# Final norm and output stage folded into the last round of the second FFN, with its buffers moved and its semaphores recounted

A Trainium2 kernel in raw Bass, reviewed for correctness before it was run.

## The reference

~~~python
import math
import jax, jax.numpy as jnp
from jax import lax
import numpy as np
D_MODEL = 1024
BATCH = 1
SEQ = 1024
DEPTH = 1
DEC_BATCH = 1
DEC_SEQ = 512
PAST_LEN = 128
D_FF = 2816
N_HEADS_A = 8
N_KV_A = 2
HEAD_DIM_A = 64
GROUP_A = N_HEADS_A // N_KV_A
WINDOW = 128
BLOCK = 128
N_HEADS_B = 8
Q_LORA = 256
KV_LORA = 128
NOPE_B = 64
ROPE_B = 32
QK_DIM_B = NOPE_B + ROPE_B
V_DIM_B = 64
ROPE_THETA = 10000.0
EPS = 1e-6
A_Q = N_HEADS_A * HEAD_DIM_A
A_KV = N_KV_A * HEAD_DIM_A
IN_WIDTH = A_Q + 2 * A_KV + Q_LORA + KV_LORA + ROPE_B
MIX_WIDTH = N_HEADS_A * HEAD_DIM_A + N_HEADS_B * V_DIM_B
N_MOD = 9
kernel_name = "hymba_swa_mla_macaron_adaln_encoder"
def rmsnorm(x, g):
    xf = x.astype(jnp.float32)
    y = xf * lax.rsqrt(jnp.mean(xf * xf, axis=-1, keepdims=True) + EPS)
    return (y * g.astype(jnp.float32)).astype(x.dtype)
def modulate(h, shift, scale):
    return h * (1 + scale[:, None, :]) + shift[:, None, :]
def rope(x):
    S, d = x.shape[1], x.shape[-1]
    pos = jnp.arange(S, dtype=jnp.float32)
    inv = ROPE_THETA ** (-jnp.arange(0, d, 2, dtype=jnp.float32) / d)
    ang = pos[:, None] * inv[None, :]
    cos = jnp.cos(ang)[None, :, None, :]
    sin = jnp.sin(ang)[None, :, None, :]
    xf = x.astype(jnp.float32)
    x1, x2 = xf[..., : d // 2], xf[..., d // 2:]
    out = jnp.concatenate([x1 * cos - x2 * sin, x2 * cos + x1 * sin], axis=-1)
    return out.astype(x.dtype)
def swiglu(h, wg, wu, wd):
    return (jax.nn.silu(h @ wg) * (h @ wu)) @ wd
def window_attention(q, k, v, sink):
    B, S, H, d = q.shape
    nb = S // BLOCK
    qb = q.reshape(B, nb, BLOCK, N_KV_A, GROUP_A, d)
    pad = ((0, 0), (BLOCK, BLOCK), (0, 0), (0, 0))
    kp = jnp.pad(k, pad).reshape(B, nb + 2, BLOCK, N_KV_A, d)
    vp = jnp.pad(v, pad).reshape(B, nb + 2, BLOCK, N_KV_A, d)
    kw = jnp.concatenate([kp[:, :-2], kp[:, 1:-1], kp[:, 2:]], axis=2)
    vw = jnp.concatenate([vp[:, :-2], vp[:, 1:-1], vp[:, 2:]], axis=2)
    s = jnp.einsum('bnqhgd,bnjhd->bnhgqj', qb, kw).astype(jnp.float32) / math.sqrt(d)
    qi = jnp.arange(BLOCK)[:, None]
    kj = jnp.arange(3 * BLOCK)[None, :]
    band = jnp.abs(kj - BLOCK - qi) <= WINDOW
    kpos = jnp.arange(nb)[:, None] * BLOCK + jnp.arange(3 * BLOCK)[None, :] - BLOCK
    inside = (kpos >= 0) & (kpos < S)
    mask = band[None, :, :] & inside[:, None, :]
    s = jnp.where(mask[None, :, None, None, :, :], s, -1e30)
    sk = sink.astype(jnp.float32).reshape(N_KV_A, GROUP_A)[None, None, :, :, None, None]
    m = jnp.maximum(jnp.max(s, axis=-1, keepdims=True), sk)
    p = jnp.exp(s - m)
    p = p / (jnp.sum(p, axis=-1, keepdims=True) + jnp.exp(sk - m))
    o = jnp.einsum('bnhgqj,bnjhd->bnqhgd', p.astype(v.dtype), vw)
    return o.reshape(B, S, H * d)
def dense_attention(q, k, v):
    B, S, H, dq = q.shape
    nb = S // BLOCK
    qb = q.reshape(B, nb, BLOCK, H, dq).transpose(1, 0, 2, 3, 4)
    scale = 1.0 / math.sqrt(dq)
    def one(qblk):
        s = jnp.einsum('bqhd,bkhd->bhqk', qblk, k).astype(jnp.float32) * scale
        p = jax.nn.softmax(s, axis=-1)
        return jnp.einsum('bhqk,bkhd->bqhd', p.astype(v.dtype), v)
    o = lax.map(one, qb)
    return o.transpose(1, 0, 2, 3, 4).reshape(B, S, H * v.shape[-1])
def token_mixing(h, w_in, swa_q_norm, swa_k_norm, swa_sink, mla_q_lora_norm, mla_w_uq,
                 mla_kv_lora_norm, mla_w_ukv, mla_q_norm, mla_k_norm, w_out):
    B, S, _ = h.shape
    z = h @ w_in
    cuts = np.cumsum([A_Q, A_KV, A_KV, Q_LORA, KV_LORA]).tolist()
    qa, ka, va, cq, ckv, kr = jnp.split(z, cuts, axis=-1)
    qa = rope(rmsnorm(qa.reshape(B, S, N_HEADS_A, HEAD_DIM_A), swa_q_norm))
    ka = rope(rmsnorm(ka.reshape(B, S, N_KV_A, HEAD_DIM_A), swa_k_norm))
    va = va.reshape(B, S, N_KV_A, HEAD_DIM_A)
    oa = window_attention(qa, ka, va, swa_sink)
    qb = (rmsnorm(cq, mla_q_lora_norm) @ mla_w_uq).reshape(B, S, N_HEADS_B, QK_DIM_B)
    kv = (rmsnorm(ckv, mla_kv_lora_norm) @ mla_w_ukv).reshape(B, S, N_HEADS_B, NOPE_B + V_DIM_B)
    k_nope, vb = kv[..., :NOPE_B], kv[..., NOPE_B:]
    k_rope = jnp.broadcast_to(kr[:, :, None, :], (B, S, N_HEADS_B, ROPE_B))
    kb = jnp.concatenate([k_nope, k_rope], axis=-1)
    qb = rmsnorm(qb, mla_q_norm)
    kb = rmsnorm(kb, mla_k_norm)
    qb = jnp.concatenate([qb[..., :NOPE_B], rope(qb[..., NOPE_B:])], axis=-1)
    kb = jnp.concatenate([kb[..., :NOPE_B], rope(kb[..., NOPE_B:])], axis=-1)
    ob = dense_attention(qb, kb, vb)
    return jnp.concatenate([oa, ob], axis=-1) @ w_out
def setup_inputs(seed: int = 0) -> dict:
    key = jax.random.key(seed)
    ks = jax.random.split(key, 32)
    f32 = jnp.float32
    def nrm(k, shape, std):
        return jax.random.normal(k, shape, f32) * std
    def gain(k, dim):
        return 1.0 + 0.02 * jax.random.normal(k, (DEPTH, dim), f32)
    L = DEPTH
    return {
        "x_prompt": nrm(ks[0], (BATCH, SEQ, D_MODEL), 1.0),
        "x_sample": nrm(ks[1], (DEC_BATCH, DEC_SEQ, D_MODEL), 1.0),
        "c_prompt": nrm(ks[2], (BATCH, D_MODEL), 1.0),
        "c_sample": nrm(ks[3], (DEC_BATCH, D_MODEL), 1.0),
        "ada_w": nrm(ks[4], (L, D_MODEL, N_MOD * D_MODEL), D_MODEL ** -0.5),
        "ada_b": nrm(ks[5], (L, N_MOD * D_MODEL), 0.02),
        "ffn1_norm": gain(ks[6], D_MODEL),
        "ffn1_wg": nrm(ks[7], (L, D_MODEL, D_FF), D_MODEL ** -0.5),
        "ffn1_wu": nrm(ks[8], (L, D_MODEL, D_FF), D_MODEL ** -0.5),
        "ffn1_wd": nrm(ks[9], (L, D_FF, D_MODEL), D_FF ** -0.5),
        "mix_norm": gain(ks[10], D_MODEL),
        "w_in": nrm(ks[11], (L, D_MODEL, IN_WIDTH), D_MODEL ** -0.5),
        "swa_q_norm": gain(ks[12], HEAD_DIM_A),
        "swa_k_norm": gain(ks[13], HEAD_DIM_A),
        "swa_sink": nrm(ks[14], (L, N_HEADS_A), 0.5),
        "mla_q_lora_norm": gain(ks[15], Q_LORA),
        "mla_w_uq": nrm(ks[16], (L, Q_LORA, N_HEADS_B * QK_DIM_B), Q_LORA ** -0.5),
        "mla_kv_lora_norm": gain(ks[17], KV_LORA),
        "mla_w_ukv": nrm(ks[18], (L, KV_LORA, N_HEADS_B * (NOPE_B + V_DIM_B)), KV_LORA ** -0.5),
        "mla_q_norm": gain(ks[19], QK_DIM_B),
        "mla_k_norm": gain(ks[20], QK_DIM_B),
        "w_out": nrm(ks[21], (L, MIX_WIDTH, D_MODEL), MIX_WIDTH ** -0.5),
        "ffn2_norm": gain(ks[22], D_MODEL),
        "ffn2_wg": nrm(ks[23], (L, D_MODEL, D_FF), D_MODEL ** -0.5),
        "ffn2_wu": nrm(ks[24], (L, D_MODEL, D_FF), D_MODEL ** -0.5),
        "ffn2_wd": nrm(ks[25], (L, D_FF, D_MODEL), D_FF ** -0.5),
        "final_norm": gain(ks[26], D_MODEL),
    }
def reference(x_prompt, x_sample, c_prompt, c_sample, ada_w, ada_b, ffn1_norm, ffn1_wg, ffn1_wu,
              ffn1_wd, mix_norm, w_in, swa_q_norm, swa_k_norm, swa_sink, mla_q_lora_norm, mla_w_uq,
              mla_kv_lora_norm, mla_w_ukv, mla_q_norm, mla_k_norm, w_out, ffn2_norm, ffn2_wg,
              ffn2_wu, ffn2_wd, final_norm):
    def trunk(x, c):
        for l in range(DEPTH):
            mod = jax.nn.silu(c) @ ada_w[l] + ada_b[l]
            sh1, sc1, g1, sh2, sc2, g2, sh3, sc3, g3 = jnp.split(mod, N_MOD, axis=-1)
            h = modulate(rmsnorm(x, ffn1_norm[l]), sh1, sc1)
            x = x + 0.5 * g1[:, None, :] * swiglu(h, ffn1_wg[l], ffn1_wu[l], ffn1_wd[l])
            h = modulate(rmsnorm(x, mix_norm[l]), sh2, sc2)
            y = token_mixing(h, w_in[l], swa_q_norm[l], swa_k_norm[l], swa_sink[l],
                             mla_q_lora_norm[l], mla_w_uq[l], mla_kv_lora_norm[l], mla_w_ukv[l],
                             mla_q_norm[l], mla_k_norm[l], w_out[l])
            x = x + g2[:, None, :] * y
            h = modulate(rmsnorm(x, ffn2_norm[l]), sh3, sc3)
            x = x + 0.5 * g3[:, None, :] * swiglu(h, ffn2_wg[l], ffn2_wu[l], ffn2_wd[l])
            x = rmsnorm(x, final_norm[l])
        return x
    y_prompt = trunk(x_prompt, c_prompt)
    y_sample = trunk(x_sample, c_sample)
    return (y_prompt, y_sample)
_drawn_inputs = setup_inputs
def setup_inputs(seed=0):
    import zlib
    import numpy as np
    out = dict(_drawn_inputs(seed))
    spreads = {}
    factors = {'ffn1_norm': 6.682,
     'mix_norm': 8.0,
     'swa_q_norm': 8.0,
     'swa_k_norm': 8.0,
     'swa_sink': 8.0,
     'mla_q_lora_norm': 8.0,
     'mla_kv_lora_norm': 8.0,
     'mla_q_norm': 8.0,
     'mla_k_norm': 8.0,
     'ffn2_norm': 7.522,
     'final_norm': 2.823}
    for name, (base, spread) in spreads.items():
        noise = np.random.default_rng([zlib.crc32(name.encode()), seed]).standard_normal(out[name].shape)
        drawn = base * np.exp(spread * noise) if base else spread * noise
        out[name] = __import__('jax').numpy.asarray(drawn.astype(out[name].dtype))
    for name, factor in factors.items():
        out[name] = (out[name] * factor).astype(out[name].dtype)
    return out
~~~

## The kernel before

This version passed the check below.

Parts that the change does not touch are left out, as marked.

~~~python
from contextlib import ExitStack
import concourse.bass as bass
import numpy as np
from concourse import mybir
F32 = mybir.dt.float32
F32R = mybir.dt.float32r
BF16 = mybir.dt.bfloat16
ALU = mybir.AluOpType
ACT = mybir.ActivationFunctionType
AX_X = mybir.AxisListType.X
P = 128
D = 1024
KD = D // P
S_PROMPT, S_SAMPLE = 1024, 512
TOK = S_PROMPT + S_SAMPLE
CH = 512
NCH = TOK // CH
NT = TOK // P
TPC = CH // P
F = 2816
FT = F // P
N_MOD = 9
NJ = N_MOD * KD
EPS = 1e-6
HA, KVA, DA = 8, 2, 64
HB, NOPE, ROPE, VB = 8, 64, 32, 64
QKB = NOPE + ROPE
QL, KVL = 256, 128
W_IN = HA * DA + 2 * KVA * DA + QL + KVL + ROPE
SH1, SC1, G1, SH2, SC2, G2, SH3, SC3, G3 = range(N_MOD)
ROW_G = NJ
ROW_QL = ROW_G + 3 * KD
ROW_KVL = ROW_QL + QL // P
ROW_QN = ROW_KVL + 1
ROW_KN = ROW_QN + 1
ROW_C = ROW_KN + 1
NROW = ROW_C + 2 * KD
QR, PR, MR = 4, 3, 5
AR = 3
ADA_FIRST = 3 * KD
ADA_ITS = 8
ADA_PER = (NJ - ADA_FIRST) // ADA_ITS
ADA_AT = (1, 2, 3, 7, 8, 9)
def build(nc, io):
    with ExitStack() as ctx:
        def sem(name):
            return ctx.enter_context(nc.semaphore(name))
        def sb(scope, name, shape, dt=F32):
            return scope.enter_context(nc.sbuf_tensor(name, shape, dt))
        PS = ctx.enter_context(nc.psum_tensor("PS", [P, 8, 512], F32))
        ident = sb(ctx, "ident", [P, P])
        ones = sb(ctx, "ones", [P, P])
        eps_col = sb(ctx, "eps_col", [P, 3])
        par = sb(ctx, "par", [P, NROW])
        mod = sb(ctx, "mod", [P, NJ, NCH])
        by_block = mod[:, :, :].rearrange("p (b r k) c -> p b r k c", b=3, r=3)
        hscale, hgate = by_block[:, :, 1, :, :], by_block[:, :, 2, :, :]
        y_st = sb(ctx, "y_st", [P, 2, 2])
        silu_c = sb(ctx, "silu_c", [P, KD, 2])
        XT = sb(ctx, "XT", [P, KD, TOK])
        def placed(offset, items):
            with ExitStack() as e:
                if offset:
                    e.enter_context(nc.sbuf_tensor(f"pad_{items[0][0]}", [P, offset // 4], F32))
                return [e.enter_context(nc.sbuf_tensor(name, shape, dt)) for name, shape, dt in items]
        s0 = ExitStack()
        ada_w_sb = sb(s0, "ada_w_sb", [P, 2, KD, NCH, CH])
        s0.close()
        sH = ExitStack()
        H_hi = sb(sH, "H_hi", [P, KD, TOK], F32R)
        H_lo = sb(sH, "H_lo", [P, KD, TOK], F32R)
        s1 = ExitStack()
        XR = 4
        x_in = sb(s1, "x_in", [P, XR, D])
        s1.close()
        sW = ExitStack()
        W_hi = sb(sW, "W_hi", [P, 3, KD * P], F32R)
        W_lo = sb(sW, "W_lo", [P, 3, KD * P], F32R)
# ... lines 79 to 83 left out
        ada_row = sb(s2, "ada_row", [2, 2, CH])
        x_sq = sb(s2, "x_sq", [P, 4, CH])
        rstd = sb(s2, "rstd", [P, NCH, CH])
        xn = sb(s2, "xn", [P, 2, CH])
        s2.close()
        s3 = ExitStack()
        hid_hi = sb(s3, "hid_hi", [P, 2, TOK], F32R)
        s3t = ExitStack()
        hid_g = sb(s3t, "hid_g", [P, 2, TOK])
        s3t.close()
        hid_lo = sb(s3, "hid_lo", [P, 2, TOK], F32R)
        s3.close()
        s4 = ExitStack()
        x_out = sb(s4, "x_out", [P, 2, KD, P])
        y_sb = sb(s4, "y_sb", [P, 2, D])
        y_sq = sb(s4, "y_sq", [P, D])
        fgain = sb(s4, "fgain", [P, D])
        s4.close()
        sW.close()
        sA = ExitStack()
        q_ring = sb(sA, "q_ring", [P, QR, 2, CH], F32R)
        k_hi = sb(sA, "k_hi", [P, 2 * S_PROMPT], F32R)
        k_lo = sb(sA, "k_lo", [P, 2 * S_PROMPT], F32R)
        vv = sb(sA, "vv", [P, 2, S_PROMPT // P, 2, VB + 2])
        probs = sb(sA, "probs", [P, PR, CH])
        acc = sb(sA, "acc", [P, 2, CH])
        o_sb = sb(sA, "o_sb", [P, 2 * CH])
        mbuf = sb(sA, "mbuf", [P, MR, QKB + 8])
        esink = sb(sA, "esink", [P, MR, 4])
        rden = sb(sA, "rden", [P, 2, 4])
# ... lines 114 to 123 left out
        sb(sS, "o_swa_lo", [P, KD // 2, TOK], F32R)
        swa_v = sb(sS, "swa_v", [P, NT, KVA, DA + 2])
        sS.close()
        uq_hi, uq_lo, ukv_hi, ukv_lo, win_hi, win_lo = placed(0, [
            ("uq_hi", [P, 2, HB * QKB], F32R), ("uq_lo", [P, 2, HB * QKB], F32R),
            ("ukv_hi", [P, HB * (NOPE + VB)], F32R), ("ukv_lo", [P, HB * (NOPE + VB)], F32R),
            ("win_hi", [P, KD, W_IN], F32R), ("win_lo", [P, KD, W_IN], F32R)])
        uq_in, = placed(6144, [("uq_in", [P, 2, HB * QKB], F32)])
        ukv_in, = placed(16384, [("ukv_in", [P, HB * (NOPE + VB)], F32)])
        win_in, st, krs, krr, kr_t, kr_r = placed(58368, [
            ("win_in", [P, KD, W_IN], F32), ("st", [P, 32], F32), ("krs", [P, 16], F32), ("krr", [P, NT, ROPE], F32),
            ("kr_t", [P, ROPE], F32), ("kr_r", [P, ROPE], F32)])
        HW = 2 * KD * TOK * 4
        hn, qT_st, ht_hi, kT_st = placed(HW, [
            ("hn", [P, KD, P], F32), ("qT_st", [QKB, 2, HB, P], F32R), ("ht_hi", [P, KD, P], F32R),
            ("kT_st", [QKB, 2, HB, P], F32R)])
        rstd_m, gw_a, gw_b, rope_in, ropeb_in, tab_a, tab_bk, tab_bq, cT_hi, cT_lo = placed(HW + 24576, [
            ("rstd_m", [P, TOK], F32), ("gw_a", [P, 2, 2, DA], F32), ("gw_b", [P, 2, 2, ROPE], F32),
            ("rope_in", [P, 2 * DA + 2 * ROPE], F32), ("ropeb_in", [P, 2 * ROPE], F32),
            ("tab_a", [P, 2, 2, DA], F32), ("tab_bk", [P, 2, ROPE], F32), ("tab_bq", [P, 2, ROPE], F32),
            ("cT_hi", [P, 3, P], F32R), ("cT_lo", [P, 3, P], F32R)])
        z_sb, z_sq, sw_hl, qb_sb, kb_sb, vb_sb, ht_lo = placed(HW + 37888, [
            ("z_sb", [P, W_IN], F32), ("z_sq", [P, 5 * P], F32), ("sw_hl", [P, 2, 5 * P], F32R),
            ("qb_sb", [P, HB, QKB], F32), ("kb_sb", [P, HB, QKB], F32), ("vb_sb", [P, HB, VB + 2], F32),
            ("ht_lo", [P, KD, P], F32R)])
        m_sq = kb_sb
        x_sqm, = placed(HW + 37888, [("x_sqm", [P, 2, 2, TOK], F32)])
        scr_sw = nc.dram_tensor("scr_sw", (NT, P, 2, 5 * P), F32, kind="Internal").ap()
        scr_va = nc.dram_tensor("scr_va", (NT, P, KVA * DA), F32, kind="Internal").ap()
        scr_qb = nc.dram_tensor("scr_qb", (2, QKB, HB, TOK), F32, kind="Internal").ap()
        scr_kb = nc.dram_tensor("scr_kb", (2, QKB, HB, TOK), F32, kind="Internal").ap()
        scr_vb = nc.dram_tensor("scr_vb", (NT, P, HB * (VB + 2)), F32, kind="Internal").ap()
# ... lines 156 to 159 left out
        N_MW = len(mix_pieces)
        Z_COLS = ((0, 512), (512, 768), (768, W_IN))
# ... lines 162 to 208 left out
        class Steps:
# ... lines 210 to 215 left out
            def tick(self, step):
                assert self.steps[self.i % len(self.steps)] == step, (step, self.i)
                self.i += 1
                return self.sem, 1
        def start_counts(eng, owner):
            for s in Steps.made:
                if s.owner == owner:
# ... lines 223 to 250 left out
        att_set, ones_rows = sem("att_set"), sem("ones_rows")
        mw_landed = [sem(f"mw_landed{i}") for i in range(N_MW)]
        mw_hi_ready, mw_ready = sem("mw_hi_ready"), sem("mw_ready")
        rope_landed, ropeb_landed, gains_landed = sem("rope_landed"), sem("ropeb_landed"), sem("gains_landed")
        ones_set = sem("ones_set")
        va_written, sw_written, vb_written = sem("va_written"), sem("sw_written"), sem("vb_written")
        mq_written, mk_written = sem("mq_written"), sem("mk_written")
        att_consts, swa_landed = sem("att_consts"), sem("swa_landed")
        k_landed, v_landed = [sem(f"k_landed{i}") for i in range(6)], [sem(f"v_landed{i}") for i in range(2)]
        q_landed = [sem(f"q_landed{i}") for i in range(QR)]
        wo_landed = [sem(f"wo_landed{i}") for i in range(2)]
        wo_hi, wo_ready, wo_done, wo_added = sem("wo_hi"), sem("wo_ready"), sem("wo_done"), sem("wo_added")
        x_staged, y_turned, y_scaled, y_summed = sem("x_staged"), sem("y_turned"), sem("y_scaled"), sem("y_summed")
        y_root, y_rstd, fgain_landed = sem("y_root"), sem("y_rstd"), sem("fgain_landed")
        y_written = [sem(f"y_written{i}") for i in range(2)]
        block = ctx.enter_context(nc.Block())
        RS, WS, DS = 2, 3, 2
        NPAIR = FT // 2
        UNITS = 6
        PER_FFN = NPAIR * UNITS
        STEPS = NCH * 4 + NCH * KD
        def gu_step(f, it, n, c):
            return it * STEPS + (f * NPAIR * STEPS + STEPS + n * NCH + c + 1)
        def down_step(f, it, i):
            return it * STEPS + (f * NPAIR * STEPS + STEPS + 4 * NCH + i + 1)
        def pair_start(f, it):
            return it * STEPS + (f * NPAIR * STEPS + STEPS)
        def ffn_rounds(eng, f, body):
            if f == 1:
                with eng.Fori(0, NPAIR) as it:
                    body(it, False)
                return
            body(0, False)
            with eng.Fori(1, 1 + ADA_ITS) as it:
                body(it, True)
            for it in range(1 + ADA_ITS, NPAIR):
                body(it, False)
        def last_round(it):
            return isinstance(it, int) and it == NPAIR - 1
        def ada_unit(it, r):
            return it * ADA_PER + (r - ADA_PER)
        def ada_load(sp, it, r):
            for q in range(KD // 2):
                i = r * (KD // 2) + q
# ... lines 295 to 297 left out
        def ffn_loads(sp, f):
            wg, wu, wd = (io[f"ffn{f + 1}_{w}"][0] for w in ("wg", "wu", "wd"))
            wg = wg.rearrange("(k p) f -> p k f", p=P)
            wu = wu.rearrange("(k p) f -> p k f", p=P)
            def body(it, ada):
                for n in range(UNITS):
                    sp.wait_ge(w_ready, it * UNITS + (f * PER_FFN + n + 1))
# ... lines 305 to 317 left out
        def ffn_split_hi(act, f, it, n):
            act.wait_ge(raw_landed[n % RS], (it * (UNITS // RS) + (f * PER_FFN + n - n % RS) // RS + 1) * 16)
            act.wait_ge(ffn_steps, pair_start(f, it - 1) + 4 * NCH if n == 0 else
                        pair_start(f, it) + (0, 0, 0, NCH, 2 * NCH, 3 * NCH)[n])
            act.activation(W_hi[:, n % WS, :], raw[:, n % RS, :], ACT.Copy).then_inc(w_hi_ready, 1)
# ... lines 323 to 339 left out
        def ffn_split_lo(pool, f):
            base = f * PER_FFN
            def body(it, ada):
                for n in range(UNITS):
                    pool.wait_ge(w_hi_ready, it * UNITS + (base + n + 1))
                    pool.tensor_tensor(W_lo[:, n % WS, :], raw[:, n % RS, :], W_hi[:, n % WS, :].bitcast(F32),
                                       ALU.subtract).then_inc(w_ready, 1)
            ffn_rounds(pool, f, body)
        def three_pass(pe, out, w_hi, w_lo, m_hi, m_lo, first, last):
            pe.matmul(out, w_hi, m_hi, start=first, stop=False)
            pe.matmul(out, w_hi, m_lo, start=False, stop=False)
            return pe.matmul(out, w_lo, m_hi, start=False, stop=last)
        def ada_reduce(pe, it, r):
            if r == 0:
                pe.wait_ge(acc_done, it * (NCH * KD) + DS)
            pe.wait_ge(ada_chain, ada_unit(it, r) * KD + (KD + 2 * AR))
            for s in range(2):
# ... lines 357 to 359 left out
        def ffn_pe(pe, f):
            def body(it, ada):
                for n in range(4):
                    t, role = n // 2, n % 2
                    pe.wait_ge(w_ready, it * UNITS + (f * PER_FFN + n + 1 + RS))
                    for c in range(NCH):
# ... lines 366 to 368 left out
                        for k in range(KD):
                            col = slice(c * CH, (c + 1) * CH)
                            w = slice(k * P, (k + 1) * P)
                            mm = three_pass(pe, PS[:, 3 * role + c, :], W_hi[:, n % WS, w], W_lo[:, n % WS, w],
                                            H_hi[:, k, col], H_lo[:, k, col], k == 0, k == KD - 1)
                        mm.then_inc(ffn_steps, 1)
                        if ada and n * NCH + c in ADA_AT:
                            ada_reduce(pe, it, ADA_AT.index(n * NCH + c))
# ... lines 377 to 379 left out
                    pe.wait_ge(ada_mod_kept, it)
                for c in range(NCH):
                    pe.wait_ge(hid_ready, it * 6 + (f * FT * NCH + NCH + c + 1 + 3))
                    for m in range(KD):
                        i = c * KD + m
                        pe.wait_ge(acc_done, it * (NCH * KD) + (f * NPAIR * NCH * KD + i + 1))
                        for t in range(2):
                            w = slice(m * P, (m + 1) * P)
                            col = slice(c * CH, (c + 1) * CH)
                            mm = three_pass(pe, PS[:, 6 + i % DS, :], W_hi[:, 1 + t, w], W_lo[:, 1 + t, w],
                                            hid_hi[:, t, col], hid_lo[:, t, col], t == 0, t == 1)
                        mm.then_inc(ffn_steps, 1)
                    if f == 0 and last_round(it) and c > 0:
                        sums_pe(pe, 1, c - 1)
                if f == 0 and last_round(it):
                    sums_pe(pe, 1, NCH - 1)
            ffn_rounds(pe, f, body)
        def ffn_act(act, f):
            def body(it, ada):
                for n in range(4):
                    if f == 1 or n == 3 or not isinstance(it, int) or it > 0:
                        ffn_split_hi(act, f, it, n)
                for t in range(2):
                    for c in range(NCH + 1):
                        if c < NCH:
                            act.wait_ge(ffn_steps, gu_step(f, it, 2 * t, c))
                            act.activation(hid_g[:, t, c * CH:(c + 1) * CH], PS[:, c, :], ACT.Silu).then_inc(silu_done, 1)
                        if c > 0:
                            i = t * NCH + c - 1
                            act.wait_ge(prod_done, it * 6 + (f * FT * NCH + i + 1 + 3))
                            if i == 0:
                                act.wait_ge(ffn_steps, pair_start(f, it))
                            act.activation(hid_hi[:, t, (c - 1) * CH:c * CH], PS[:, 3 + c - 1, :],
                                           ACT.Copy).then_inc(hid_hi_done, 1)
# ... lines 414 to 432 left out
        def ffn_dve(dve, f):
            g = 2 * f
            def body(it, ada):
                for t in range(2):
                    for r in range(3 * t, 3 * t + 3) if ada else ():
                        ada_sum(dve, it, r)
                    for c in range(NCH):
                        i = t * NCH + c
                        dve.wait_ge(silu_done, it * 6 + (f * FT * NCH + i + 1 + 3))
                        dve.wait_ge(ffn_steps, gu_step(f, it, 2 * t + 1, c))
                        col = slice(c * CH, (c + 1) * CH)
                        dve.tensor_tensor(PS[:, 3 + c, :], hid_g[:, t, col], PS[:, 3 + c, :], ALU.mult).then_inc(prod_done, 1)
                        dve.wait_ge(hid_hi_done, it * 6 + (f * FT * NCH + i + 1))
                        dve.tensor_tensor(hid_lo[:, t, col], PS[:, 3 + c, :], hid_hi[:, t, col].bitcast(F32),
                                          ALU.subtract).then_inc(hid_ready, 1)
                        if ada and i == NCH:
                            ada_mods(dve, it)
                if f == 0 and last_round(it):
                    later_mods(dve)
                for i in range(NCH * KD):
                    c, m = i // KD, i % KD
                    dve.wait_ge(ffn_steps, down_step(f, it, i))
                    xt = XT[:, m, c * CH:(c + 1) * CH]
                    dve.scalar_tensor_tensor(out=xt, in0=PS[:, 6 + i % DS, :], scalar=hgate[:, g, m, c:c + 1], in1=xt,
                                             op0=ALU.mult, op1=ALU.add).then_inc(acc_done, 1)
                    if f == 0 and last_round(it):
                        if i == KD + 5:
                            pair_up(dve, 1, 0)
                        if i == 2 * KD + 3:
                            root_dve(dve, 1, 0)
                        if i == 2 * KD + 5:
                            pair_up(dve, 1, 1)
                if f == 0 and last_round(it):
                    root_dve(dve, 1, 1)
                    pair_up(dve, 1, 2)
                    root_dve(dve, 1, 2)
            ffn_rounds(dve, f, body)
        def later_mods(dve):
            dve.wait_ge(ada_mod_kept, ADA_ITS)
            for b in (1, 2):
                for c in range(NCH):
                    sc, g = (SC1, SC2, SC3)[b] * KD, (G1, G2, G3)[b] * KD
                    dve.scalar_tensor_tensor(out=hscale[:, b, :, c], in0=mod[:, sc:sc + KD, c], scalar=1.0,
                                             in1=par[:, ROW_G + b * KD:ROW_G + (b + 1) * KD],
                                             op0=ALU.add, op1=ALU.mult)
# ... lines 478 to 480 left out
        NPP = KD // 2
# ... lines 482 to 488 left out
        def sums_act(act, b, c):
            i, col = b * NCH + c, slice(c * CH, (c + 1) * CH)
            if b == 1:
                act.wait_ge(acc_done, DS + (NPAIR - 1) * NCH * KD + (c + 1) * KD)
            for j, k in enumerate((4, 5, 6, 7, 0, 1, 2, 3)):
                if b == 0 and j == 4:
                    act.wait_ge(x_kept_v, 2 + TPC * (c + 1))
                act.wait_ge(sq_used, i * NPP + j // 2 + 1)
                act.activation(sq_slot(i, j), XT[:, k, col], ACT.Square).then_inc(sq_ready, 1)
        def pair_up(eng, b, c):
            i = b * NCH + c
            for p in range(NPP):
                eng.wait_ge(sq_ready, i * KD + 2 * p + 2)
                eng.tensor_tensor(sq_slot(i, 2 * p), sq_slot(i, 2 * p), sq_slot(i, 2 * p + 1), ALU.add).then_inc(sq_paired, 1)
        def root_act(act, b, c):
            i = b * NCH + c
            act.wait_ge(sq_used, i * NPP + (NPP + 2))
            act.activation(rstd_of(i), PS[:, (6, 5, 6)[b], :], ACT.Sqrt, bias=eps_col[:, 0:1],
                           scale=1.0 / D).then_inc(root_ready, 1)
        def sums_pe(pe, b, c):
            i = b * NCH + c
# ... lines 510 to 514 left out
        def root_dve(dve, b, c):
            i = b * NCH + c
            dve.wait_ge(root_ready, i + 2)
            dve.reciprocal(rstd_of(i), rstd_of(i)).then_inc(rstd_ready, 1)
        def apply_act(act, f, c):
            i, col = f * NCH + c, slice(c * CH, (c + 1) * CH)
            for k in range(KD):
                act.wait_ge(xn_ready, i * KD + (k + 1))
                act.activation(H_hi[:, k, col], xn[:, k % 2, :], ACT.Identity,
                               bias=mod[:, (SH1, SH3)[f] * KD + k, c:c + 1]).then_inc(hi_ready, 1)
        def apply_dve(dve, f, c):
            i, col = f * NCH + c, slice(c * CH, (c + 1) * CH)
# ... lines 527 to 559 left out
        def start_loads(sp):
            sp.wait_ge(consts_set, 1)
            for src, r0, nr, w in row_plan:
                sp.dma_start(rows[r0:r0 + nr, 0:w], src).then_inc(rows_landed, 16)
            sp.dma_start(ident[:, :], io["ident"]).then_inc(consts_landed, 16)
            for t in range(NT):
                x, r = (io["x_prompt"], t * P) if t < S_PROMPT // P else (io["x_sample"], t * P - S_PROMPT)
# ... lines 567 to 602 left out
        def start_pe(pe):
# ... lines 604 to 608 left out
            pe.wait_ge(consts_landed, 16)
            pe.transpose(PS[:, 4, 0:NROW], rows[0:NROW, :], ident[0:NROW, 0:NROW]).then_inc(par_psum, 1)
            x_turn(pe, 0)
            x_turn(pe, 1)
# ... lines 613 to 637 left out
        def start_act(act):
# ... lines 639 to 659 left out
            apply_act(act, 0, 0)
            act.wait_ge(x_turned, NT + 2)
            ffn_split_hi(act, 0, 0, 0)
            ffn_split_hi(act, 0, 0, 1)
# ... lines 664 to 718 left out
        def mix_weight_loads(sp):
            sp.wait_ge(ffn_steps, gu_step(0, NPAIR - 1, 3, NCH - 1))
            for i, (src, raw_, _, _) in enumerate(mix_pieces):
                sp.dma_start(raw_, src).then_inc(mw_landed[i], 16)
# ... lines 723 to 734 left out
        Z_PARTS = ((0, 3), (3, 6), (6, KD))
# ... lines 736 to 801 left out
        def act_z2(act, u):
# ... lines 803 to 808 left out
            act.wait_ge(aZ.sem, aZ.at(u, "c_squares"))
            act.activation(z_sq[:, 0:640], z_sb[:, 0:640], ACT.Square).then_inc(*aZ.tick("squares"))
            act.wait_ge(aZ.sem, aZ.at(u, "squares"))
            act.activation(st[:, 10:11], st[:, 10:11], ACT.Sqrt, bias=eps_col[:, 0:1], scale=1.0 / QL)
# ... lines 813 to 825 left out
        def act_m(act, u):
# ... lines 827 to 830 left out
            act.activation(q2, PS[:, 6:8, 0:384], ACT.Copy)
            act.activation(s2_, PS[:, 6:8, 0:384], ACT.Square).then_inc(*aM.tick("q_copied"))
            act.wait_ge(pM.sem, pM.at(u, "kv"))
            act.wait_ge(vb_written, (u - 1) * 16 + 32)
            kv = PS[:, 4:6, :].rearrange("p b (h c) -> p (b h) c", c=NOPE + VB)
            act.activation(vb_sb[:, :, 0:VB], kv[:, :, NOPE:NOPE + VB], ACT.Copy).then_inc(*aM.tick("v_copied"))
            act.wait_ge(vM.sem, vM.at(u, "q_sum"))
            act.activation(m_sq[:, :, 0:NOPE], kv[:, :, 0:NOPE], ACT.Square).then_inc(*aM.tick("k_square"))
            act.activation(st[:, 16:24], st[:, 16:24], ACT.Sqrt, bias=eps_col[:, 2:3]).then_inc(*aM.tick("q_root"))
            act.wait_ge(vM.sem, vM.at(u, "k_sum"))
            act.activation(st[:, 24:32], st[:, 24:32], ACT.Sqrt, bias=eps_col[:, 0:1], scale=1.0 / QKB) \
               .then_inc(*aM.tick("k_root"))
        def act_t(act, u):
            act.wait_ge(pT_.sem, pT_.at(u, "qT"))
            act.wait_ge(mq_written, (u - 1) * 32 + 64)
            act.activation(qT_st[:, 0, :, :].rearrange("p (b h) t -> p b (h t)", b=2), PS[0:QKB, 4:6, :], ACT.Copy,
                           scale=par[0:QKB, ROW_QN:ROW_QN + 1]).then_inc(*aT.tick("qT"))
            act.wait_ge(pT_.sem, pT_.at(u, "kT"))
            act.wait_ge(mk_written, (u - 1) * 32 + 64)
            act.activation(kT_st[:, 0, :, :].rearrange("p (b h) t -> p b (h t)", b=2), PS[0:QKB, 6:8, :], ACT.Copy,
                           scale=par[0:QKB, ROW_KN:ROW_KN + 1]).then_inc(*aT.tick("kT"))
        def act_s(act, u):
            act.wait_ge(pS.sem, pS.at(u, "swT"))
# ... lines 854 to 856 left out
        def dve_z(dve, u):
            dve.wait_ge(aZ.sem, aZ.at(u, "c_root"))
            dve.reciprocal(st[:, 10:12], st[:, 10:12]).then_inc(*vZ.tick("c_rstd"))
            dve.wait_ge(vZ.sem, vZ.at(u, "c_rstd"))
            dve.tensor_scalar(z_sb[:, 768:1024], z_sb[:, 768:1024], st[:, 10:11], None, ALU.mult)
# ... lines 862 to 869 left out
            dve.wait_ge(aZ.sem, aZ.at(u, "qk_root"))
            dve.reciprocal(st[:, 0:10], st[:, 0:10]).then_inc(*vZ.tick("qk_rstd"))
            dve.wait_ge(vZ.sem, vZ.at(u, "qk_rstd"))
            dve.tensor_tensor(zqk, zqk, st[:, 0:10, None].to_broadcast([P, HA + KVA, DA]), ALU.mult) \
# ... lines 874 to 901 left out
        def dve_m(dve, u):
# ... lines 903 to 916 left out
            dve.wait_ge(aM.sem, aM.at(u, "q_root"))
            dve.reciprocal(st[:, 16:24], st[:, 16:24]).then_inc(*vM.tick("q_rstd"))
            dve.wait_ge(vM.sem, vM.at(u, "q_rstd"))
            dve.tensor_tensor(qb_sb[:, :, :], qb_sb[:, :, :], st[:, 16:24].unsqueeze(2).to_broadcast([P, HB, QKB]), ALU.mult) \
# ... lines 921 to 926 left out
            dve.wait_ge(aM.sem, aM.at(u, "k_root"))
            dve.reciprocal(st[:, 24:32], st[:, 24:32]).then_inc(*vM.tick("k_rstd"))
            dve.wait_ge(vM.sem, vM.at(u, "k_rstd"))
            dve.wait_ge(gZ.sem, gZ.at(u, "kr2"))
# ... lines 931 to 985 left out
        def sp_z(sp, u):
            sp.wait_ge(aZ.sem, aZ.at(u, "z_copied"))
            sp.dma_start(scr_va[bass.ds(u, 1)].rearrange("a p c -> p (a c)"), z_sb[:, 640:768]).then_inc(va_written, 16)
        def sp_rope(sp, u):
            sp.wait_ge(gZ.sem, gZ.at(u - 1, "tables"))
            sp.dma_start(rope_in[:, :], io["rope"][bass.ds(u, 1)].rearrange("a p d -> p (a d)")).then_inc(rope_landed, 16)
        def sp_ropeb(sp, u):
            sp.wait_ge(gM.sem, gM.at(u - 1, "table"))
# ... lines 994 to 1004 left out
        def sp_t(sp, u):
            for st_, scr, lo, written in ((qT_st, scr_qb, "q_lo", mq_written), (kT_st, scr_kb, "k_lo", mk_written)):
                sp.wait_ge(vT.sem, vT.at(u, lo))
                for i in range(2):
                    sp.dma_start(scr[i, :, :, tok(u)], st_[:, i, :, :].bitcast(F32)).then_inc(written, 16)
        def turns(eng, plan):
            lags = [lag for _, lag in plan]
            lo, hi = max(lags), NT + min(lags)
# ... lines 1013 to 1046 left out
        VW = DA + 2
# ... lines 1048 to 1064 left out
        N_SWA = len(units)
# ... lines 1066 to 1069 left out
        NU = len(units)
# ... lines 1071 to 1206 left out
        def act_max_row(act, un):
            act.wait_ge(m_turned, un.u + 1)
            r, which = (DA, 1) if un.swa else (QKB, 0)
            act.activation(q_ring[r:r + 1, un.slot, which, :], PS[r:r + 1, 6, :], ACT.Copy, scale=-1.0).then_inc(m_row, 1)
        def act_sink(act, un):
            if un.swa:
# ... lines 1213 to 1271 left out
        def dve_scale(dve, un):
# ... lines 1273 to 1275 left out
            if un.swa:
# ... lines 1277 to 1279 left out
                dve.wait_ge(den_chain, un.u + 1)
                dve.reciprocal(den, den).then_inc(rden_ready, 1)
            else:
                dve.reciprocal(den.unsqueeze(2), out[:, :, VB:VB + 1]).then_inc(rden_ready, 1)
            dve.wait_ge(rden_ready, un.u + 1)
            if un.u >= 2:
# ... lines 1286 to 1301 left out
        def attention_dve(dve):
# ... lines 1303 to 1325 left out
            for un in units[-3:]:
                dve_turn(dve, un)
        def mix_written(eng):
            eng.wait_ge(va_written, 16 * (NT + 1))
            eng.wait_ge(sw_written, 16 * (NT + 1))
            eng.wait_ge(mq_written, 32 * (NT + 1))
            eng.wait_ge(mk_written, 32 * (NT + 1))
            eng.wait_ge(vb_written, 16 * (NT + 1))
        def attention_pool(pool):
            mix_written(pool)
# ... lines 1336 to 1338 left out
        def attention_loads(sp):
            mix_written(sp)
            sp.dma_start(sink[:, :], io["swa_sink"][0, :].partition_broadcast(P)).then_inc(att_consts, 16)
            sp.dma_start(mask3[:, :, :], io["mask"]).then_inc(att_consts, 16)
            for g in range(KVA):
                rows_ = slice(g * DA, (g + 1) * DA)
# ... lines 1345 to 1367 left out
            def load_k(seq, head):
# ... lines 1369 to 1376 left out
                for dst, i in ((k_hi, 0), (k_lo, 1)):
                    sp.dma_start(dst[0:QKB, c:c + n * P].bitcast(F32),
                                 scr_kb[i, :, head, first * P:(first + n) * P]).then_inc(k_landed[slot], 16)
            def load_v(seq, pair):
                first, n = seqs[seq]
                job = seq * (HB // 2) + pair
                if job >= 2:
                    before = (seq, pair - 2) if pair >= 2 else (0, pair + 2)
                    sp.wait_ge(pv_done, last_step[unit_of(before[0], 2 * before[1] + 1, seqs[before[0]][1] // TPC - 1).u] + 1)
                sp.dma_start(vv[:, job % 2, 0:n, :, :].rearrange("p t e c -> p t (e c)"),
                             scr_vb[first:first + n, :, pair * 2 * VW:(pair + 1) * 2 * VW]
# ... lines 1388 to 1440 left out
                            mm = three_pass(pe, PS[:, 3 * n + c, :], W_hi[:, n, w], W_lo[:, n, w],
                                            H_hi[:, k, col], H_lo[:, k, col], k == 0, k == KD - 1)
                        mm.then_inc(wo_done, 1)
        def wo_dve(dve):
            with dve.Fori(0, KD // 2) as it:
                for n in range(2):
                    for c in range(NCH):
                        dve.wait_ge(wo_done, it * 6 + (3 * n + c + 1 + 6))
                        xt = XT[:, bass.ds(it * 2 + n, 1), c * CH:(c + 1) * CH]
                        dve.scalar_tensor_tensor(out=xt, in0=PS[:, 3 * n + c, :].unsqueeze(1),
                                                 scalar=hgate[:, 1, bass.ds(it * 2 + n, 1), c:c + 1], in1=xt,
                                                 op0=ALU.mult, op1=ALU.add).then_inc(wo_added, 1)
        def last_pe(pe):
            pe.sem_inc(y_turned, 2)
            with pe.Fori(0, NT // 2) as it:
                for n in range(2):
                    pe.wait_ge(x_staged, it * 2 + (n + 1))
                    pe.wait_ge(y_scaled, it * 2 + (n + 1))
                    for k in range(KD):
                        mm = pe.transpose(PS[:, 2 * n + k // 4, (k % 4) * P:(k % 4 + 1) * P], x_out[:, n, k, :], ident[:, :])
                    mm.then_inc(y_turned, 1)
        def last_act(act):
            with act.Fori(0, NT // 2) as it:
                for n in range(2):
                    act.wait_ge(y_turned, it * 2 + (n + 3))
                    act.wait_ge(y_scaled, it * 2 + (n + 1))
                    act.activation(y_sq[:, :], PS[:, 2 * n:2 * n + 2, :].rearrange("p b c -> p (b c)"), ACT.Square,
                                   accum_out=y_st[:, n, 0:1]).then_inc(y_summed, 1)
                    act.wait_ge(y_summed, it * 2 + (n + 1))
                    act.activation(y_st[:, n, 1:2], y_st[:, n, 0:1], ACT.Sqrt, bias=eps_col[:, 0:1], scale=1.0 / D) \
                       .then_inc(y_root, 1)
        def last_dve(dve):
            dve.sem_inc(y_scaled, 2)
            dve.wait_ge(fgain_landed, 16)
            with dve.Fori(0, NT // 2) as it:
                for n in range(2):
                    dve.wait_ge(y_turned, it * 2 + (n + 1))
                    dve.tensor_copy(x_out[:, n, :, :], XT[:, :, bass.ds((it * 2 + n) * P, P)]).then_inc(x_staged, 1)
                for n in range(2):
                    dve.wait_ge(y_root, it * 2 + (n + 1))
                    dve.reciprocal(y_st[:, n, 1:2], y_st[:, n, 1:2]).then_inc(y_rstd, 1)
                    dve.wait_ge(y_rstd, it * 2 + (n + 1))
                    dve.wait_ge(y_written[n], it * 16 + 16)
                    dve.scalar_tensor_tensor(out=y_sb[:, n, :], in0=PS[:, 2 * n:2 * n + 2, :].rearrange("p b c -> p (b c)"),
                                             scalar=y_st[:, n, 1:2], in1=fgain[:, :], op0=ALU.mult, op1=ALU.mult) \
                       .then_inc(y_scaled, 1)
        def last_dma(sp):
            sp.wait_ge(acc_done, DS + 2 * NPAIR * NCH * KD)
            sp.dma_start(fgain[:, :], io["final_norm"][0, :].partition_broadcast(P)).then_inc(fgain_landed, 16)
            sp.sem_inc(y_written[0], 16)
            sp.sem_inc(y_written[1], 16)
            for y, first, tiles in ((io["y_prompt"], 0, S_PROMPT // P), (io["y_sample"], S_PROMPT // P, S_SAMPLE // P)):
                with sp.Fori(0, tiles // 2) as it:
                    for n in range(2):
                        sp.wait_ge(y_scaled, it * 2 + (first + n + 3))
                        sp.dma_start(y[0, bass.ds((it * 2 + n) * P, P), :], y_sb[:, n, :]).then_inc(y_written[n], 16)
            for n in range(2):
                sp.wait_ge(y_written[n], 16 + 16 * NT // 2)
        @block.sync
        def _(sp):
            sp.sem_inc(va_written, 16)
            sp.sem_inc(sw_written, 16)
            sp.sem_inc(vb_written, 16)
            sp.sem_inc(mq_written, 32)
            sp.sem_inc(mk_written, 32)
            start_loads(sp)
            ffn_loads(sp, 0)
            mix_weight_loads(sp)
            mix_dma(sp)
            attention_loads(sp)
# ... lines 1511 to 1513 left out
            last_dma(sp)
        @block.tensor
        def _(pe):
            start_counts(pe, "pe")
            pe.sem_inc(wo_done, 6)
            start_pe(pe)
            ffn_pe(pe, 0)
            mix_pe(pe)
            attention_pe(pe)
            wo_pe(pe)
            norm_pe(pe)
            ffn_pe(pe, 1)
            last_pe(pe)
        @block.scalar
        def _(act):
            start_counts(act, "act")
            start_act(act)
            ffn_act(act, 0)
            mix_act(act)
            attention_act(act)
            wo_split_hi(act)
            act.wait_ge(wo_done, 6 + KD * NCH)
            act.wait_ge(wo_added, 6 + KD * NCH)
            norm_act(act)
            ffn_act(act, 1)
            last_act(act)
        @block.vector
        def _(dve):
            start_counts(dve, "dve")
            dve.sem_inc(wo_added, 6)
            start_dve(dve)
            ffn_dve(dve, 0)
            mix_dve(dve)
            attention_dve(dve)
            wo_dve(dve)
            norm_dve(dve)
            ffn_dve(dve, 1)
            last_dve(dve)
        @block.gpsimd
        def _(pool):
            start_counts(pool, "pool")
            pool.sem_inc(w_ready, RS)
            for c in range(NCH):
                pair_up(pool, 0, c)
            ffn_split_lo(pool, 0)
            mix_weight_lo(pool)
            mix_pool(pool)
            attention_pool(pool)
            wo_split_lo(pool)
            ffn_split_lo(pool, 1)
INPUTS = ["x_prompt", "x_sample", "c_prompt", "c_sample", "ada_w", "ada_b", "ffn1_norm", "ffn1_wg", "ffn1_wu",
# ... lines 1565 to 1581 left out
def kernel(**inputs):
# ... lines 1583 to 1586 left out
    def given(name, a):
        arrays[f"in_{name}"] = a
        io[name] = nc.dram_tensor(f"in_{name}", a.shape, mybir.dt.from_np(a.dtype), kind="ExternalInput").ap()
# ... lines 1590 to 1593 left out
    for name, s in (("y_prompt", S_PROMPT), ("y_sample", S_SAMPLE)):
        io[name] = nc.dram_tensor(f"out_{name}", (1, s, D), F32, kind="ExternalOutput").ap()
# ... lines 1596 to 1599 left out
~~~

## The change

The final transpose, RMS norm and store ran as a separate phase after the second FFN. The last FFN round is now peeled out of its loop, so each 512-token chunk can be transposed straight from `XT` while the next chunk's down projection runs. The `x_out` staging copy disappears, PSUM banks 0-5 form a ring of three tiles, and `y_sb` gets four slots. The output buffers move into the `H_hi` space that is free once the last gate/up matmuls are done, and the final gain is fetched earlier.

~~~diff
--- before.py
+++ after.py
@@ -54,16 +54,16 @@
         par = sb(ctx, "par", [P, NROW])
         mod = sb(ctx, "mod", [P, NJ, NCH])
         by_block = mod[:, :, :].rearrange("p (b r k) c -> p b r k c", b=3, r=3)
         hscale, hgate = by_block[:, :, 1, :, :], by_block[:, :, 2, :, :]
-        y_st = sb(ctx, "y_st", [P, 2, 2])
         silu_c = sb(ctx, "silu_c", [P, KD, 2])
         XT = sb(ctx, "XT", [P, KD, TOK])
         def placed(offset, items):
             with ExitStack() as e:
                 if offset:
                     e.enter_context(nc.sbuf_tensor(f"pad_{items[0][0]}", [P, offset // 4], F32))
                 return [e.enter_context(nc.sbuf_tensor(name, shape, dt)) for name, shape, dt in items]
+        HW = 2 * KD * TOK * 4
         s0 = ExitStack()
         ada_w_sb = sb(s0, "ada_w_sb", [P, 2, KD, NCH, CH])
         s0.close()
         sH = ExitStack()
@@ -92,14 +92,8 @@
         hid_g = sb(s3t, "hid_g", [P, 2, TOK])
         s3t.close()
         hid_lo = sb(s3, "hid_lo", [P, 2, TOK], F32R)
         s3.close()
-        s4 = ExitStack()
-        x_out = sb(s4, "x_out", [P, 2, KD, P])
-        y_sb = sb(s4, "y_sb", [P, 2, D])
-        y_sq = sb(s4, "y_sq", [P, D])
-        fgain = sb(s4, "fgain", [P, D])
-        s4.close()
         sW.close()
         sA = ExitStack()
         q_ring = sb(sA, "q_ring", [P, QR, 2, CH], F32R)
         k_hi = sb(sA, "k_hi", [P, 2 * S_PROMPT], F32R)
@@ -132,9 +126,11 @@
         ukv_in, = placed(16384, [("ukv_in", [P, HB * (NOPE + VB)], F32)])
         win_in, st, krs, krr, kr_t, kr_r = placed(58368, [
             ("win_in", [P, KD, W_IN], F32), ("st", [P, 32], F32), ("krs", [P, 16], F32), ("krr", [P, NT, ROPE], F32),
             ("kr_t", [P, ROPE], F32), ("kr_r", [P, ROPE], F32)])
-        HW = 2 * KD * TOK * 4
+        YR = 4
+        y_sb, y_sq, fgain = placed(0, [("y_sb", [P, YR, D], F32), ("y_sq", [P, 2, D], F32), ("fgain", [P, D], F32)])
+        y_st, = placed(HW + 24576, [("y_st", [P, NT, 2], F32)])
         hn, qT_st, ht_hi, kT_st = placed(HW, [
             ("hn", [P, KD, P], F32), ("qT_st", [QKB, 2, HB, P], F32R), ("ht_hi", [P, KD, P], F32R),
             ("kT_st", [QKB, 2, HB, P], F32R)])
         rstd_m, gw_a, gw_b, rope_in, ropeb_in, tab_a, tab_bk, tab_bq, cT_hi, cT_lo = placed(HW + 24576, [
@@ -259,11 +255,11 @@
         k_landed, v_landed = [sem(f"k_landed{i}") for i in range(6)], [sem(f"v_landed{i}") for i in range(2)]
         q_landed = [sem(f"q_landed{i}") for i in range(QR)]
         wo_landed = [sem(f"wo_landed{i}") for i in range(2)]
         wo_hi, wo_ready, wo_done, wo_added = sem("wo_hi"), sem("wo_ready"), sem("wo_done"), sem("wo_added")
-        x_staged, y_turned, y_scaled, y_summed = sem("x_staged"), sem("y_turned"), sem("y_scaled"), sem("y_summed")
+        y_turned, y_scaled, y_summed = sem("y_turned"), sem("y_scaled"), sem("y_summed")
         y_root, y_rstd, fgain_landed = sem("y_root"), sem("y_rstd"), sem("fgain_landed")
-        y_written = [sem(f"y_written{i}") for i in range(2)]
+        y_written = [sem(f"y_written{i}") for i in range(YR)]
         block = ctx.enter_context(nc.Block())
         RS, WS, DS = 2, 3, 2
         NPAIR = FT // 2
         UNITS = 6
@@ -276,10 +272,11 @@
         def pair_start(f, it):
             return it * STEPS + (f * NPAIR * STEPS + STEPS)
         def ffn_rounds(eng, f, body):
             if f == 1:
-                with eng.Fori(0, NPAIR) as it:
+                with eng.Fori(0, NPAIR - 1) as it:
                     body(it, False)
+                body(NPAIR - 1, False)
                 return
             body(0, False)
             with eng.Fori(1, 1 + ADA_ITS) as it:
                 body(it, True)
@@ -388,12 +385,17 @@
                             col = slice(c * CH, (c + 1) * CH)
                             mm = three_pass(pe, PS[:, 6 + i % DS, :], W_hi[:, 1 + t, w], W_lo[:, 1 + t, w],
                                             hid_hi[:, t, col], hid_lo[:, t, col], t == 0, t == 1)
                         mm.then_inc(ffn_steps, 1)
+                        if f == 1 and last_round(it) and c > 0 and m % 2 == 1:
+                            y_turn(pe, (c - 1) * TPC + m // 2)
                     if f == 0 and last_round(it) and c > 0:
                         sums_pe(pe, 1, c - 1)
                 if f == 0 and last_round(it):
                     sums_pe(pe, 1, NCH - 1)
+                if f == 1 and last_round(it):
+                    for j in range(TPC):
+                        y_turn(pe, (NCH - 1) * TPC + j)
             ffn_rounds(pe, f, body)
         def ffn_act(act, f):
             def body(it, ada):
                 for n in range(4):
@@ -454,15 +456,20 @@
                     dve.wait_ge(ffn_steps, down_step(f, it, i))
                     xt = XT[:, m, c * CH:(c + 1) * CH]
                     dve.scalar_tensor_tensor(out=xt, in0=PS[:, 6 + i % DS, :], scalar=hgate[:, g, m, c:c + 1], in1=xt,
                                              op0=ALU.mult, op1=ALU.add).then_inc(acc_done, 1)
+                    if f == 1 and last_round(it) and c > 0 and m % 2 == 0 and i > KD:
+                        y_scale(dve, (c - 1) * TPC + m // 2 - 1 if m > 0 else (c - 1) * TPC - 1)
                     if f == 0 and last_round(it):
                         if i == KD + 5:
                             pair_up(dve, 1, 0)
                         if i == 2 * KD + 3:
                             root_dve(dve, 1, 0)
                         if i == 2 * KD + 5:
                             pair_up(dve, 1, 1)
+                if f == 1 and last_round(it):
+                    for t in range((NCH - 1) * TPC - 1, NT):
+                        y_scale(dve, t)
                 if f == 0 and last_round(it):
                     root_dve(dve, 1, 1)
                     pair_up(dve, 1, 2)
                     root_dve(dve, 1, 2)
@@ -1449,54 +1456,48 @@
                         xt = XT[:, bass.ds(it * 2 + n, 1), c * CH:(c + 1) * CH]
                         dve.scalar_tensor_tensor(out=xt, in0=PS[:, 3 * n + c, :].unsqueeze(1),
                                                  scalar=hgate[:, 1, bass.ds(it * 2 + n, 1), c:c + 1], in1=xt,
                                                  op0=ALU.mult, op1=ALU.add).then_inc(wo_added, 1)
-        def last_pe(pe):
-            pe.sem_inc(y_turned, 2)
-            with pe.Fori(0, NT // 2) as it:
-                for n in range(2):
-                    pe.wait_ge(x_staged, it * 2 + (n + 1))
-                    pe.wait_ge(y_scaled, it * 2 + (n + 1))
-                    for k in range(KD):
-                        mm = pe.transpose(PS[:, 2 * n + k // 4, (k % 4) * P:(k % 4 + 1) * P], x_out[:, n, k, :], ident[:, :])
-                    mm.then_inc(y_turned, 1)
+        def y_bank(t):
+            return 2 * (t % 3)
+        def y_turn(pe, t):
+            pe.wait_ge(acc_done, DS + (2 * NPAIR - 1) * NCH * KD + (t // TPC + 1) * KD)
+            if t >= 3:
+                pe.wait_ge(y_scaled, t - 2)
+            for k in range(KD):
+                mm = pe.transpose(PS[:, y_bank(t) + k // 4, (k % 4) * P:(k % 4 + 1) * P], XT[:, k, t * P:(t + 1) * P],
+                                  ident[:, :])
+            mm.then_inc(y_turned, 1)
+        def y_psum(t):
+            return PS[:, y_bank(t):y_bank(t) + 2, :].rearrange("p b c -> p (b c)")
         def last_act(act):
-            with act.Fori(0, NT // 2) as it:
-                for n in range(2):
-                    act.wait_ge(y_turned, it * 2 + (n + 3))
-                    act.wait_ge(y_scaled, it * 2 + (n + 1))
-                    act.activation(y_sq[:, :], PS[:, 2 * n:2 * n + 2, :].rearrange("p b c -> p (b c)"), ACT.Square,
-                                   accum_out=y_st[:, n, 0:1]).then_inc(y_summed, 1)
-                    act.wait_ge(y_summed, it * 2 + (n + 1))
-                    act.activation(y_st[:, n, 1:2], y_st[:, n, 0:1], ACT.Sqrt, bias=eps_col[:, 0:1], scale=1.0 / D) \
-                       .then_inc(y_root, 1)
-        def last_dve(dve):
-            dve.sem_inc(y_scaled, 2)
-            dve.wait_ge(fgain_landed, 16)
-            with dve.Fori(0, NT // 2) as it:
-                for n in range(2):
-                    dve.wait_ge(y_turned, it * 2 + (n + 1))
-                    dve.tensor_copy(x_out[:, n, :, :], XT[:, :, bass.ds((it * 2 + n) * P, P)]).then_inc(x_staged, 1)
-                for n in range(2):
-                    dve.wait_ge(y_root, it * 2 + (n + 1))
-                    dve.reciprocal(y_st[:, n, 1:2], y_st[:, n, 1:2]).then_inc(y_rstd, 1)
-                    dve.wait_ge(y_rstd, it * 2 + (n + 1))
-                    dve.wait_ge(y_written[n], it * 16 + 16)
-                    dve.scalar_tensor_tensor(out=y_sb[:, n, :], in0=PS[:, 2 * n:2 * n + 2, :].rearrange("p b c -> p (b c)"),
-                                             scalar=y_st[:, n, 1:2], in1=fgain[:, :], op0=ALU.mult, op1=ALU.mult) \
-                       .then_inc(y_scaled, 1)
+            for t in range(NT):
+                act.wait_ge(y_turned, t + 1)
+                if t >= 2:
+                    act.wait_ge(y_summed, t - 1)
+                act.activation(y_sq[:, t % 2, :], y_psum(t), ACT.Square, accum_out=y_st[:, t, 0:1]).then_inc(y_summed, 1)
+                act.wait_ge(y_summed, t + 1)
+                act.activation(y_st[:, t, 1:2], y_st[:, t, 0:1], ACT.Sqrt, bias=eps_col[:, 0:1], scale=1.0 / D) \
+                   .then_inc(y_root, 1)
+        def y_scale(dve, t):
+            if t == 0:
+                dve.wait_ge(fgain_landed, 16)
+            dve.wait_ge(y_root, t + 1)
+            dve.reciprocal(y_st[:, t, 1:2], y_st[:, t, 1:2]).then_inc(y_rstd, 1)
+            dve.wait_ge(y_rstd, t + 1)
+            if t >= YR:
+                dve.wait_ge(y_written[t % YR], 16 * (t // YR))
+            dve.scalar_tensor_tensor(out=y_sb[:, t % YR, :], in0=y_psum(t), scalar=y_st[:, t, 1:2], in1=fgain[:, :],
+                                     op0=ALU.mult, op1=ALU.mult).then_inc(y_scaled, 1)
         def last_dma(sp):
-            sp.wait_ge(acc_done, DS + 2 * NPAIR * NCH * KD)
+            sp.wait_ge(ffn_steps, gu_step(1, NPAIR - 1, 3, NCH - 1))
             sp.dma_start(fgain[:, :], io["final_norm"][0, :].partition_broadcast(P)).then_inc(fgain_landed, 16)
-            sp.sem_inc(y_written[0], 16)
-            sp.sem_inc(y_written[1], 16)
-            for y, first, tiles in ((io["y_prompt"], 0, S_PROMPT // P), (io["y_sample"], S_PROMPT // P, S_SAMPLE // P)):
-                with sp.Fori(0, tiles // 2) as it:
-                    for n in range(2):
-                        sp.wait_ge(y_scaled, it * 2 + (first + n + 3))
-                        sp.dma_start(y[0, bass.ds((it * 2 + n) * P, P), :], y_sb[:, n, :]).then_inc(y_written[n], 16)
-            for n in range(2):
-                sp.wait_ge(y_written[n], 16 + 16 * NT // 2)
+            for t in range(NT):
+                y, r = (io["y_prompt"], t * P) if t < S_PROMPT // P else (io["y_sample"], t * P - S_PROMPT)
+                sp.wait_ge(y_scaled, t + 1)
+                sp.dma_start(y[0, r:r + P, :], y_sb[:, t % YR, :]).then_inc(y_written[t % YR], 16)
+            for i in range(YR):
+                sp.wait_ge(y_written[i], 16 * (NT // YR))
         @block.sync
         def _(sp):
             sp.sem_inc(va_written, 16)
             sp.sem_inc(sw_written, 16)
@@ -1522,9 +1523,8 @@
             attention_pe(pe)
             wo_pe(pe)
             norm_pe(pe)
             ffn_pe(pe, 1)
-            last_pe(pe)
         @block.scalar
         def _(act):
             start_counts(act, "act")
             start_act(act)
@@ -1547,9 +1547,8 @@
             attention_dve(dve)
             wo_dve(dve)
             norm_dve(dve)
             ffn_dve(dve, 1)
-            last_dve(dve)
         @block.gpsimd
         def _(pool):
             start_counts(pool, "pool")
             pool.sem_inc(w_ready, RS)
~~~

## The check

The check is the build for the chip, then a run in the instruction-level simulator with its race detector on. The run must end, and the outputs must be finite and agree with the reference within bounds. The ways it can end:

A. it passes
B. a data race: two accesses to the same memory (SBUF, PSUM or DRAM) that nothing orders, a PSUM bank conflict among them
C. a semaphore race: a wait that different increments can meet, or an increment or clear that is not ordered with a wait and can change what the wait sees
D. deadlock or hang: instructions wait on each other for ever, whether the build finds the cycle, the simulator stops, or the run times out
E. NaN or inf turns up in an output or on the way
F. wrong values: finite, but they differ from the reference by more than the check allows
G. a read of memory that was never written or still holds another tile's data, or an access out of bounds
H. the build refuses the kernel: no space, an operand or instruction that the hardware rules do not allow, or a check of the builder such as low-precision accumulation
I. the chip stops the program with an error

## The review, before the run

**PSUM banks 0-5 (most exposed).** `y_bank(t) = 2 * (t % 3)` reuses the gate banks 0-2 and up banks 3-5. PE enters chunk 1 once `hid_ready` covers t=1, c=1, so c=2 (banks 2 and 5) might still be in use.
- `y_turn` first waits `acc_done >= DS + (2*NPAIR-1)*NCH*KD + (t//TPC+1)*KD`, which is 2+504+8 = 514 for tiles 0-3.
- DVE reaches its first accumulation only after all six `hid_lo` subtractions. Each of those waited for `hid_hi_done`, which follows ACT's Silu reads. All gate/up readers are therefore ordered before the first transpose.
- Reuse within the ring is ordered by `pe.wait_ge(y_scaled, t - 2)`, meaning scale t-3 is done. That scale waited for `y_root`, so ACT's Square is done too.
- Down accumulation stays in banks 6 and 7, so no open accumulation group shares a bank with a transpose.

**XT.** Transposes of chunk c-1 wait for all eight of its accumulations. DVE is then writing other columns.

**Order of tiles.**
- PE turns tiles 0-3 after m=1,3,5,7 of c=1, tiles 4-7 in c=2, and 8-11 after the loop.
- DVE scales 0,1,2 at c=1, m=2,4,6. The guard `i > KD` skips i=8. It scales 3,4,5,6 at c=2, m=0,2,4,6, then 7-11. Each tile appears once, in order.

**Deadlock.**
- Scale 0 (after accumulation 10) needs turn 0 (after step 9), which needs accumulations 0-7. Those have no scale before them.
- Turn 4 (after step 17) needs accumulation 15. Scale 2 is the last scale that stands before that, and turn 2 came after step 13.
- Scale 3 follows accumulation 16, and turn 3 came after step 15.
- Turn 8 needs accumulation 23, behind scale 6, and turn 6 came after step 21.
- Turn 11 needs scale 8, which needs only turn 8.
- ACT enters `last_act` after its last splits and waits only for `y_turned` and its own sums. No cycle was found.

**`y_sb`, `y_sq`, `fgain`.** They take 16384+8192+4096 = 28672 bytes at offset 0, all inside `H_hi` (49152 bytes). The `fgain` DMA waits for `gu_step(1, NPAIR - 1, 3, NCH - 1)`, the last reader of H. The ACT and DVE writes follow `y_turned`, which PE raises later still.

**`y_st`.** It takes 96 bytes at `HW + 24576`, just past `W_lo` (2 × 12288). The tensor there is probably `raw` slot 0; its declaration is not shown. Loads stop at unit 5 of the last round, ACT waited for `raw_landed`, and the Pool reads feed `w_ready`, needed for the down projection. All of that precedes the first `y_turned`. Columns are distinct per tile, so ACT and DVE do not reuse them. Earlier, `rstd_m` was placed at the same offset.

**Stores.**
- Scale t waits `y_written[t % YR] >= 16 * (t // YR)`. At t=4 that is 16, at t=8 it is 32.
- A slot's next DMA is issued only after that scale, so each semaphore has one DMA in flight. The Trainium skill's DMA page asks for exactly this.
- The final wait is 48, for three stores per slot. The initial increments of `y_turned`, `y_scaled` and `y_written` are gone, and every wait is rebased to match.

**Peeled round.** All engines use `ffn_rounds`, so f=1 runs 10+1 rounds everywhere. The counts are linear in `it`, and integer rounds already exist for f=0. `last_round(it)` can now be true for f=1. Every older visible use is guarded by `f == 0 and`, but the tail of `ffn_act` is not shown.

**Shapes and numerics.** The tile layout, fp32 transpose, Square with `accum_out`, Sqrt, reciprocal and gain are as before. Sample rows start at t=8 with `t * P - S_PROMPT`. Same-engine dependencies have waits (`y_summed`, `y_rstd`). SBUF use shrinks; semaphores grow by one.

Least trusted: the `y_st` alias, together with unshown code keyed on `last_round`.

Chances: A 88%, B 4%, C 1%, D 2%, E 1%, F 1%, G 1%, H 2%, I 0%.

Forecast: A

## The result

The version passed the check. It also gave the right result on a Trainium2 chip.

## Which parts matter

Each of these was run through the same check:

- the change without its part at lines 263 to 282 (from `x_staged, y_turned, y_scaled, y_summed = sem("x_staged"), sem("y_turne`) of the kernel before: was refused by the build ("IndexError: list index out of range /   line 1594, in kernel: build(nc, io) /   line 1499, in build: @block.sync")

## Why

The kernel passed the check and was right on a chip. The orders below are read from the code and agree with both runs.

**PSUM banks 0-5.** The tile ring takes the banks that gate and up results have just used.
- `y_turn` waits `DS + (2 * NPAIR - 1) * NCH * KD + (t // TPC + 1) * KD`. That is 2 + 504 + 8 = 514 for tiles 0-3.
- In the DVE body every `hid_lo` subtraction, and with it the ACT read behind `hid_hi_done`, stands before the first accumulation. All old readers are therefore done at 514.
- Inside the ring, `pe.wait_ge(y_scaled, t - 2)` means that scale t-3 is done. That scale waited for `y_root`, hence for ACT's Square of the same banks. A wait on `t - 3` would let PE overwrite banks that the scale of tile t-3 may still read (not run).

**Interleaving on PE and DVE.** Step i on PE waits `acc_done` for i + 1 within the round. The count starts at `DS` = 2, so it needs accumulation i-2.
- Turns 0-3 stand after steps 9, 11, 13, 15, turns 4-7 after 17, 19, 21, 23, and the rest after the loop.
- Scales 0-2 stand after accumulations 10, 12, 14, and scales 3-6 after 16, 18, 20, 22.
- Scale 3 after accumulation 16 needs turn 3, which follows step 15. Step 15 needs accumulation 13, and turn 3 needs scale 0. All of these come earlier.
- The slack is small. With scale 3 directly after accumulation 12, PE at step 15 would wait for accumulation 13. DVE, short of it, would wait for turn 3, which PE has only after step 15 (not run).
- The guard `i > KD` matters: at i = 8 the index expression gives tile -1.

**The peeled round.** `last_round` needs an integer `it`. Had f = 1 kept one `Fori` over all rounds, no `y_turn` would be emitted, and ACT would wait at `act.wait_ge(y_turned, t + 1)` for ever (not run).

**Space taken from `H_hi`.** `y_sb`, `y_sq` and `fgain` cover 28672 bytes of its 49152. The gain DMA waits for `gu_step(1, NPAIR - 1, 3, NCH - 1)`, which is 804, the last gate/up step and so the last reader of H. The gain itself lies on k = 4, columns 0-1023 of `H_hi`, which step 803 (n = 3, c = 1) reads last. A wait on 802 or less would let the DMA overwrite operands still being read (not run). The engine writes follow `y_turned`, which comes later still.

**Output slots.** A scale waits `16 * (t // YR)` on its slot's own semaphore, and the slot's next store follows that scale. Each semaphore has one DMA in flight, and the last wait is 16 * 3 = 48. The old initial increments are gone together with the offsets in the waits.

**The part left out.** Without lines 263 to 282 the build stopped in `@block.sync` with "IndexError: list index out of range". Those lines hold both the list of `YR` entries for `y_written` and the peel. A list of two entries fails at `y_written[t % YR]` for t = 2, which fits the message. The run shows that the longer list is needed. It says nothing about the peel, since the build stopped in the first engine's block.

**Not settled.** The bytes under `y_st` at `HW + 24576` belong to a tensor whose declaration is left out. The passing runs show no conflict there, but no line shown proves the order.

## On a chip

Here the chip run was made and was right. In general a simulator pass leaves timing open: the Trainium skill's PSUM page says the hardware neither arbitrates nor stalls on two engines in one bank and quadrant, and its VectorE page says a same-engine read can be stale without a semaphore. The code guards the banks with `acc_done`, `y_turned`, `y_root` and `y_scaled`, and the same-engine reads with `y_summed` and `y_rstd`.

## The review in hindsight

The forecast was right. Two steps decided it. One was the count of 514 on `acc_done`, tied to the DVE order in which all `hid_lo` subtractions come before the first accumulation. The other was listing turns and scales by their step and accumulation numbers to look for a cycle.

The deadlock list has a loose line: "Turn 11 needs scale 8, which needs only turn 8." On DVE scale 8 also stands behind scale 7, which needs turn 7, and it waits for 32 on `y_written[0]`, the stores of tiles 0 and 4. Both are earlier work, so the conclusion stands.

The list also left PE's own `acc_done` wait per step unused. That wait, accumulation i-2 before step i, limits how early scales such as scale 3 may be placed, beside the `acc_done` wait in `y_turn`. Naming the `y_st` alias as least trusted was fair; the passing runs raise nothing against it.

## What to carry to other kernels

When a trailing phase is folded into a loop's last round, list for each engine where the new instructions stand among the old ones. Then check every wait against that list, including the old back-pressure waits. When a buffer ring changes its depth, check that the list of semaphores grows with it: here the old two-entry list, left in place, stopped the build. Keep one completion semaphore per slot with one DMA in flight, as the Trainium skill's DMA page advises, and recount the waits when initial increments are removed.
